# A change to a kernel

A Trainium2 kernel in Tile for eight cores. Each change is traced through the code before it is run; then its result is given, and at the end why.

## The inputs

From the reference program:

~~~python
D_MODEL = 1024
BATCH = 1
SEQ = 512
DEPTH = 1
N_HEADS = 8
HEAD_DIM = 64
N_KV = 2
GQA = N_HEADS // N_KV
CMP_BLOCK = 32
CMP_STRIDE = 16
SLC_BLOCK = 64
N_SLC = 16
WINDOW = 512
Q_BLOCK = 128
SLC_Q_BLOCK = 64
FORCE_SCORE = 1e4
SCALE = 1.0 / math.sqrt(HEAD_DIM)
CONV_WIDTH = D_MODEL
CONV_K = 3
D_FF = 4 * D_MODEL
EPS = 1e-6
NEG_INF = -1e30
QW = N_HEADS * HEAD_DIM
KVW = N_KV * HEAD_DIM
SPLITS = (QW, KVW, KVW, KVW, KVW, KVW, KVW, 3 * N_HEADS,
          CONV_WIDTH, CONV_WIDTH, CONV_WIDTH, D_MODEL, D_MODEL)
PROJ_WIDTH = sum(SPLITS)
SPLIT_POINTS = tuple(int(v) for v in np.cumsum(SPLITS)[:-1])
kernel_name = "hybrid_nsa_shortconv_gated_block"
_drawn_inputs = setup_float32
def setup_float32(seed: int = 0) -> dict:
    key = jax.random.key(0)
    ks = jax.random.split(key, 16)
    nrm = jax.random.normal
    L = DEPTH
    return {
        "x": nrm(ks[0], (BATCH, SEQ, D_MODEL), jnp.float32),
        "norm1_g": 1.0 + 0.1 * nrm(ks[1], (L, D_MODEL), jnp.float32),
        "w_in": nrm(ks[2], (L, D_MODEL, PROJ_WIDTH), jnp.float32) * D_MODEL ** -0.5,
        "q_norm_g": 1.0 + 0.1 * nrm(ks[3], (L, HEAD_DIM), jnp.float32),
        "k_norm_g": 1.0 + 0.1 * nrm(ks[4], (L, 3, HEAD_DIM), jnp.float32),
        "cmp_pos_k": 0.1 * nrm(ks[5], (L, CMP_BLOCK, HEAD_DIM), jnp.float32),
        "cmp_pos_v": 0.1 * nrm(ks[6], (L, CMP_BLOCK, HEAD_DIM), jnp.float32),
        "w_cmp_k": nrm(ks[7], (L, CMP_BLOCK * HEAD_DIM, HEAD_DIM), jnp.float32) * (CMP_BLOCK * HEAD_DIM) ** -0.5,
        "w_cmp_v": nrm(ks[8], (L, CMP_BLOCK * HEAD_DIM, HEAD_DIM), jnp.float32) * (CMP_BLOCK * HEAD_DIM) ** -0.5,
        "conv_w": nrm(ks[9], (L, CONV_K, CONV_WIDTH), jnp.float32) * CONV_K ** -0.5,
        "w_branch_a": nrm(ks[10], (L, QW, D_MODEL), jnp.float32) * QW ** -0.5,
        "w_branch_b": nrm(ks[11], (L, CONV_WIDTH, D_MODEL), jnp.float32) * CONV_WIDTH ** -0.5,
        "w_out": nrm(ks[12], (L, D_MODEL, D_MODEL), jnp.float32) * D_MODEL ** -0.5,
        "norm2_g": 1.0 + 0.1 * nrm(ks[13], (L, D_MODEL), jnp.float32),
        "w_up": nrm(ks[14], (L, D_MODEL, D_FF), jnp.float32) * D_MODEL ** -0.5,
        "w_down": nrm(ks[15], (L, D_FF, D_MODEL), jnp.float32) * D_FF ** -0.5,
    }
def setup_float32(seed=0):
    import zlib
    import numpy as np
    out = dict(_drawn_inputs(seed))
    spreads = {}
    factors = {'q_norm_g': 3.747, 'k_norm_g': 4.887, 'cmp_pos_k': 8.0}
    for name, (base, spread) in spreads.items():
        noise = np.random.default_rng([zlib.crc32(name.encode()), seed]).standard_normal(out[name].shape)
        drawn = base * np.exp(spread * noise) if base else spread * noise
        out[name] = __import__('jax').numpy.asarray(drawn.astype(out[name].dtype))
    for name, factor in factors.items():
        out[name] = (out[name] * factor).astype(out[name].dtype)
    return out
def setup_inputs():
    return {k: jnp.asarray(v).astype(jnp.bfloat16) for k, v in setup_float32(0).items()}
~~~

## The kernel

This version passes the check below. Parts that the changes do not touch are left out, as marked.

~~~python
import numpy as np
from concourse import bass, mybir
from concourse.kernels.custom_comms.operand import DstId, get_peer_info, remote_transfer
from concourse.masks import make_identity
from concourse.libnrt import PhysicalAddress, logical_to_physical_core_id
BF = mybir.dt.bfloat16
F = mybir.dt.float32
ALU = mybir.AluOpType
ACT = mybir.ActivationFunctionType
POOL = mybir.EngineType.Pool
EPS = 1e-6
NEG = -1e30
def input_shard_spec():
    quad = ("core_b", "hbm")
    return {
        "w_branch_a": (None, None, quad),
        "w_branch_b": (None, None, quad),
        "w_out": (None, None, quad),
        "w_up": (None, None, quad),
        "w_down": (None, quad, None),
    }
def rank_addr(arm, r):
    base = arm.logical - arm.logical % 8
    return PhysicalAddress.from_phys(logical_to_physical_core_id(base + r), node_id=arm.node_id_4)
def transfer(arm, r, src, dst, sem, mask=None):
    pa = rank_addr(arm, r)
    reach = get_peer_info(arm.pa, pa).peer_dma_mask
    return remote_transfer(
        dst_ids=[DstId(rid=pa.rid, pnc=pa.pnc)],
        dma_engine_mask=reach if mask is None else mask & reach,
        remote_sem=sem.sem,
        src=src,
        dst=dst,
    )
def a2a_masks(arm):
    masks = {}
    far = [r for r in range(8) if get_peer_info(arm.pa, rank_addr(arm, r)).peer_dma_mask != 0xFFFF]
    near = [r for r in range(8) if r not in far]
    reach = get_peer_info(arm.pa, rank_addr(arm, far[0])).peer_dma_mask
    fe = [e for e in range(16) if reach >> e & 1]
    ne = [e for e in range(16) if e not in fe]
    for n, r in enumerate(far):
        masks[r] = 1 << fe[2 * n] | 1 << fe[2 * n + 1]
    for n, r in enumerate(near):
        masks[r] = 1 << ne[2 * n] | 1 << ne[2 * n + 1]
    return masks
def consts():
    p = np.arange(128)[:, None]
    j = np.arange(512)[None, :] - 384
    d = np.where(j <= p, (j - p).astype(np.float64), NEG)
    t = 128 * np.arange(4)[None, :, None] + np.arange(128)[:, None, None]
    ce = 16 * np.arange(32)[None, None, :] + 31
    dc = np.where((t >= ce) & (ce < 512), -(t - ce).astype(np.float64), NEG).reshape(128, 128)
    slopes = np.broadcast_to(2.0 ** -(np.arange(8) + 1.0)[None, :], (128, 8))
    valid = (np.arange(128) >= 31).astype(np.float64)[:, None]
    return np.concatenate([d, dc, slopes, valid], axis=1).astype(np.float32)
def near_masks(arm, ranks):
    per = 16 // len(ranks)
    return {r: ((1 << per) - 1) << per * n for n, r in enumerate(ranks)}
def kernel(tc, ins, outs):
# ... lines 61 to 65 left out
    NCST = 512 + 128 + 8 + 1
# ... lines 67 to 72 left out
    ) as tf, tc.sbuf_pool(name="th", bufs=4) as th:
        with tc.manual_schedule():
            def T(shape, name, dt=BF, tag=None):
                return sb.tile(shape, dt, name=name, tag=tag or name)
            def TF(name):
                return tf.tile([128, 512], F, name=name, tag="f")
            def TH(name, shape=(128, 512)):
                return th.tile(list(shape), BF, name=name, tag="h")
            def bankS(name, shape=(128, 512), dt=F):
                return pss_.tile(list(shape), dt, name=name, tag="s")
            def bankT(name, shape=(128, 512), dt=F):
                return pst_.tile(list(shape), dt, name=name, tag="t")
            def fill(name, shape=(128, 512), dt=F):
                return psc_.tile(list(shape), dt, name=name, tag="c")
            def bankX(name, shape=(128, 512), dt=F):
                return psx_.tile(list(shape), dt, name=name, tag="x")
            def bankO(name, shape=(128, 512), dt=F):
                return pso_.tile(list(shape), dt, name=name, tag="o")
            nc.scalar.preload_act_table_set("natural_log_exp_and_others")
            ones = T([128, 512], "ones")
            nc.vector.memset(ones[:], 1.0 / 1024)
            warm = fill("warm")
            for _ in range(5):
                nc.tensor.matmul(warm[:], lhsT=ones[:, 0:128], rhs=ones[:], start=True, stop=True)
            def keep_warm(name, src, n):
                w = fill(name)
                p = src.shape[0]
                for _ in range(n):
                    nc.tensor.matmul(w[:], lhsT=ones[0:p, 0:128], rhs=src, start=True, stop=True)
            def rows(ap):
                return ap.rearrange("(k p) n -> p k n", p=128)
            def kvcols(p, b):
                return rows(w_in[:, bass.ds((p // 4) * 64 + (512 + 128 * b), 64)])
            xn = T([128, 4, 1024], "xn")
            gr = T([8, 128], "gr")
# ... lines 108 to 111 left out
            wv = T([128, 8, 152], "wv")
            nc.scalar.dma_start(out=gr[:], in_=ins["norm1_g"][0].rearrange("(k p) -> k p", p=128))
            for t in range(3):
                nc.sync.dma_start(out=xn[:, t, :], in_=x[128 * t : 128 * t + 128, :])
            pidA = nc.scalar.partition_id()
            for s, b in ((2, 2), (3, 4)):
                nc.scalar.dma_start(out=wk[:, :, s, :], in_=kvcols(pidA, b))
            nc.scalar.dma_start(out=wq[:, :, 0, :], in_=rows(w_in[:, bass.ds(pidA * 64, 64)]))
            pid = nc.sync.partition_id()
            nc.sync.dma_start(out=xn[:, 3, :], in_=x[384:512, :])
            pidv = nc.vector.partition_id()
            pidg = nc.gpsimd.partition_id()
            ident = T([128, 128], "ident")
            make_identity(nc, ident[:])
            onef = T([128, 1], "onef", F)
            nc.gpsimd.memset(onef[:], 1.0)
# ... lines 128 to 136 left out
            for s, pn in enumerate(("cmp_pos_k", "cmp_pos_v")):
                nc.gpsimd.dma_start(out=pos[:, 64 * s : 64 * s + 64], in_=ins[pn][0])
            nc.gpsimd.dma_start(out=hr[0:8, :], in_=ins["norm2_g"][0].rearrange("(k p) -> k p", p=128))
            nc.gpsimd.dma_start(out=hr[8:11, :], in_=ins["conv_w"][0][:, bass.ds(pidg * 128, 128)])
            wcmp = T([128, 32, 128], "wcmp")
            nc.gpsimd.memset(wcmp[0:64, :, 64:128], 0.0)
            nc.gpsimd.memset(wcmp[64:128, :, 0:64], 0.0)
            for s, b in ((0, 0), (1, 1)):
                nc.sync.dma_start(out=wk[:, :, s, :], in_=kvcols(pid, b))
            cst = T([128, NCST], "cst", F)
            nc.sync.dma_start(out=cst[:], in_=tab[:])
            for s, (wn, pn) in enumerate((("w_cmp_k", "cmp_pos_k"), ("w_cmp_v", "cmp_pos_v"))):
                h = 64 * s
                nc.sync.dma_start(out=wcmp[h : h + 64, :, h : h + 64], in_=ins[wn][0].rearrange("(l d) o -> d l o", d=64))
            for s, b in enumerate((3, 5)):
                nc.sync.dma_start(out=wv[:, :, 64 * s : 64 * s + 64], in_=kvcols(pid, b))
            nc.sync.dma_start(out=wv[:, :, 128:152], in_=rows(w_in[:, 1280:1304]))
            wcv = T([128, 8, 3, 128], "wcv")
            for b in (1, 0, 2):
                nc.sync.dma_start(out=wcv[:, :, b, :], in_=rows(w_in[:, bass.ds(pid * 128 + (1304 + 1024 * b), 128)]))
            wg = T([128, 2, 8, 256], "wg")
            for b in (1, 0):
                nc.sync.dma_start(out=wg[:, b], in_=rows(w_in[:, bass.ds((pid % 4) * 256 + (4376 + 1024 * b), 256)]))
            wb = T([128, 8, 256], "wb")
            wa = T([128, 4, 256], "wa")
            wo = T([128, 8, 256], "wo")
            wu = T([128, 8, 1024], "wu")
            wd = T([128, 8, 2, 512], "wd")
            u = T([128, 514], "u")
            nc.gpsimd.memset(u[:, 0:2], 0.0)
            vc = T([32, 64], "vc")
            nc.gpsimd.memset(vc[:], 0.0)
            ZT = T([128, 8, 256], "ZT")
            OT = T([128, 4, 256], "OT")
            MX = [T([128, 4, 256], f"MX{c}") for c in range(2)]
            XP = [T([128, 4, 256], f"XP{c}") for c in range(2)]
            DR = [[T([128, 256], f"DR{s}{h}") for h in range(2)] for s in range(4)]
            fin = [T([128, 4, 2, 256], f"fin{h}") for h in range(2)]
            coll = tc.collective(
                replica_groups=[list(range(8))],
                shared_outs=[ZT[:], OT[:], MX[0][:], MX[1][:], XP[0][:], XP[1][:], fin[0][:], fin[1][:]]
                + [DR[s][h][:] for s in (1, 2, 3) for h in range(2)],
                sems=15,
            )
            cc = coll.__enter__()
            semZ, semO, semM0, semM1, semX0, semX1, semF0, semF1, semL, *semD = cc.sems
            def send(transfers, src, block=False):
                engines = 0
                for t in transfers:
                    engines |= t.dma_engine_mask
                cc.remote_dma_fused(transfers, local_sem=semL)
                cc.wait_inc(semL, bin(engines).count("1"), acquire_for_writing=[src], block_collective=block)
            g1f = T([128, 8], "g1f", F)
            svf = T([128, 4], "svf", F)
            hf = T([128, 11], "hf", F)
            gT = bankX("gT", (128, 8), BF)
            nc.tensor.transpose(gT[:], gr[:], ident[0:8, 0:8])
            nc.vector.tensor_copy(g1f[:], gT[:])
            xg = T([128, 8, 512], "xg")
            ssq = T([128, 4], "ssq", F)
            dump = T([128, 1024], "dump")
            ps_k, ps_q = bankS("ps_k"), bankS("ps_q")
            ps_kc = None
            def turn_x(t):
                xt = bankT(f"xt{t}", (128, 8, 128), BF)
                for k in range(8):
                    nc.tensor.transpose(xt[:, k, :], xn[:, t, 128 * k : 128 * k + 128], ident[:])
                nc.vector.tensor_tensor(xg[:, :, 128 * t : 128 * t + 128], xt[:], g1f[:].unsqueeze(2).to_broadcast([128, 8, 128]), ALU.mult)
                nc.scalar.activation(dump[:], xn[:, t, :], ACT.Square, accum_out=ssq[:, t : t + 1])
            def proj(ps, w, t):
                for k in range(8):
                    nc.tensor.matmul(ps[:, 128 * t : 128 * t + 128], lhsT=w(k), rhs=xg[:, k, 128 * t : 128 * t + 128], start=k == 0, stop=k == 7)
# ... lines 209 to 255 left out
            def norm_sum(pn, s2):
                nc.tensor.matmul(pn[:], lhsT=blk[:], rhs=s2[:], start=True, stop=False)
                nc.tensor.matmul(pn[:], lhsT=ones[:, 0:128], rhs=De[:].rearrange("p t q -> p (t q)"), start=False, stop=True)
            def kc_part(ks):
                for k in ks:
                    nc.tensor.matmul(ps_kc[:], lhsT=wk[:, k, 0:2, :], rhs=xg[:, k, :], start=k == 0, stop=k == 7)
# ... lines 262 to 294 left out
            def qk(i, b):
                n = 128 * (i + 1)
                h = 64 * b
                psss[i, b] = bankS(f"pss{i}{b}")
                nc.tensor.matmul(
                    psss[i, b][:, 0:n], lhsT=qn[h : h + 64, 128 * i : 128 * i + 128], rhs=kn[h : h + 64, 0:n], start=True, stop=True
                )
            def smax(i, b):
                n = 128 * (i + 1)
                sss[i, b] = TF(f"ss{i}{b}")
                nc.vector.tensor_tensor_reduce(
                    out=sss[i, b][:, 0:n], in0=psss[i, b][:, 0:n], in1=Bm[:, 512 - n : 512], scale=-1.0, scalar=3e38,
                    op0=ALU.add, op1=ALU.min, accum_out=nms[i][:, b : b + 1],
                )
            def pexp(i, b):
                n = 128 * (i + 1)
                nc.scalar.activation(
                    Ps[i][:, b, :], sss[i, b][:, 0:n], ACT.Exp, bias=nms[i][:, b : b + 1], scale=-1.0, accum_out=la[:, b, i : i + 1]
                )
            psv = {}
            v = T([128, 4, 152], "v")
            def vproj(i):
                if i % 2 == 0:
                    psv[i // 2] = (bankO, fill)[i // 2](f"psv{i // 2}", (128, 2, 152))
                for k in range(8):
                    nc.tensor.matmul(
                        psv[i // 2][:, i % 2, :], lhsT=xg[:, k, 128 * i : 128 * i + 128], rhs=wv[:, k, :], start=k == 0, stop=k == 7
                    )
            def vout(i):
                nc.scalar.activation(v[:, i, :], psv[i // 2][:, i % 2, :], ACT.Copy, scale=rT[:, i : i + 1])
# ... lines 325 to 330 left out
            def turn(i):
                n = 128 * (i + 1)
                ptts[i] = bankT(f"ptt{i}", (128, 2 * n), BF)
                for j in range(2 * (i + 1)):
                    nc.tensor.transpose(
                        ptts[i][:, 128 * j : 128 * j + 128], Ps[i][:].rearrange("p b n -> p (b n)")[:, 128 * j : 128 * j + 128], ident[:]
                    )
                PTs[i] = T([128, 2 * n], f"PT{i}")
            def turn_v(i):
                n = 128 * (i + 1)
                nc.vector.tensor_copy(PTs[i][:, 0:n], ptts[i][:, 0:n])
            def turn_a(i):
                n = 128 * (i + 1)
                nc.scalar.copy(PTs[i][:, n:], ptts[i][:, n:])
            def pv(i):
                for b in range(2):
                    for kt in range(i + 1):
                        j = b * (i + 1) + kt
                        nc.tensor.matmul(
                            pso[:, i, 64 * b : 64 * b + 64], lhsT=PTs[i][:, 128 * j : 128 * j + 128], rhs=v[:, kt, 64 * b : 64 * b + 64],
                            start=kt == 0, stop=kt == i,
                        )
            def combine(*tiles):
                to = {}
                for i in tiles:
                    to[i] = T([128, 64], f"to{i}", F)
                    nc.vector.scalar_tensor_tensor(to[i][:], pso[:, i, 0:64], la[:, 0, i : i + 1], oc[:, i, :], ALU.mult, ALU.add)
                for i in tiles:
                    nc.vector.scalar_tensor_tensor(o_r[:, i, :], pso[:, i, 64:128], la[:, 1, i : i + 1], to[i][:], ALU.mult, ALU.add)
            def turn_o(i):
                otr = bankT(f"otr{i}", (64, 128), BF)
                nc.tensor.transpose(otr[:], o_r[:, i, :], ident[:])
                nc.scalar.copy(oT[:, 128 * i : 128 * i + 128], otr[:])
# ... lines 364 to 370 left out
            def conv(b, ks):
                if ks[0] == 0:
                    pcv[b] = fill(f"pscv{b}")
                for k in ks:
                    nc.tensor.matmul(pcv[b][:], lhsT=wcv[:, k, b, :], rhs=xg[:, k, :], start=k == 0, stop=k == 7)
# ... lines 376 to 387 left out
            AX = mybir.AxisListType.X
# ... lines 389 to 467 left out
            )
            nc.vector.reciprocal(lc[:], lc[:])
            nc.vector.reciprocal(gs[:], gs[:])
            nc.vector.reciprocal(la[:], la[:])
            nc.vector.tensor_tensor(gs[:, 0, 0:1], gs[:, 0, 0:1], cst[:, 648:649], ALU.mult)
            nc.vector.scalar_tensor_tensor(la[:], la[:], 1e30, gs[:, 1:3, :], ALU.min, ALU.mult)
            nc.vector.scalar_tensor_tensor(lc[:], lc[:], 1e30, gs[:, 0, :], ALU.min, ALU.mult)
            pv(2)
            pco = bankX("pco", (128, 4, 64))
            for i in range(4):
                nc.tensor.matmul(pco[:, i, :], lhsT=PTc[:, 128 * i : 128 * i + 128], rhs=vc[:], start=True, stop=True)
            nc.vector.tensor_tensor(oc[:], pco[:], lc[:].unsqueeze(2).to_broadcast([128, 4, 64]), ALU.mult)
            pv(1)
# ... lines 481 to 489 left out
            turn_o(0)
            conv(2, lo4)
            conv(2, hi4)
            qv = pidv % 4
            row0 = (pidv // 4) * 256
            xo = T([128, 8, 256], "xo")
            row0g = (pidg // 4) * 256
            nc.gpsimd.tensor_copy(xo[:], xg[:, :, bass.ds(row0g, 256)])
            for t in range(3):
                nc.gpsimd.tensor_scalar(dg[:, t, :], ident[:], hf[:, 8 + t : 9 + t], None, ALU.mult)
            nc.gpsimd.tensor_tensor(c1r[:], c1[:], r2[:], ALU.mult)
            nc.gpsimd.tensor_tensor(bb[:], b0[:], rB[:], ALU.mult)
            nc.vector.tensor_tensor(u[:, 2:514], pcv[2][:], c1r[:], ALU.mult)
            rBo = T([128, 256], "rBo", F)
            nc.vector.tensor_copy(rBo[:], rB[:, bass.ds(row0, 256)])
            xTq = T([128, 2, 256], "xTq")
            xnq = T([128, 2, 256], "xnq")
            nc.vector.tensor_copy(xnq[:], xn[:, bass.ds((pidv // 4) * 2, 2), bass.ds(qv * 256, 256)])
            xtq = bankX("xtq", (128, 2, 256), BF)
            for ct in range(2):
                for t in range(2):
                    nc.tensor.transpose(xtq[:, ct, 128 * t : 128 * t + 128], xnq[:, t, 128 * ct : 128 * ct + 128], ident[:])
            nc.vector.tensor_copy(xTq[:], xtq[:])
            zero = T([128, 1], "zero", F)
            nc.gpsimd.tensor_scalar(zero[:], la[:, 0, 0:1], 0.0, None, ALU.mult)
            sg, psg, gt = {}, {}, {}
            def gate(b):
                psg[b] = (fill, bankX)[b](f"psg{b}", (128, 2, 256))
                for ct in range(2):
                    for k in range(8):
                        nc.tensor.matmul(psg[b][:, ct, :], lhsT=wg[:, b, k, 128 * ct : 128 * ct + 128], rhs=xo[:, k, :], start=k == 0, stop=k == 7)
            def gate_out(b):
                gt[b] = TH(f"gt{b}", (128, 2, 256))
                nc.vector.tensor_tensor(gt[b][:], psg[b][:], rBo[:].unsqueeze(1).to_broadcast([128, 2, 256]), ALU.mult)
                sg[b] = T([128, 2, 256], f"sg{b}")
                nc.scalar.activation(sg[b][:], gt[b][:], ACT.Sigmoid, bias=zero[:])
            gate(1)
            psy = fill("psy")
            for t in range(3):
                nc.tensor.matmul(psy[:], lhsT=dg[:, t, :], rhs=u[:, t : t + 512], start=t == 0, stop=t == 2)
            nc.vector.tensor_tensor(zT[:], psy[:], bb[:], ALU.mult)
            gate_out(1)
            gate(0)
            gate_out(0)
            for half in (1, 0):
                for arm in tc.SwitchCoreId([POOL], n=128):
                    me = arm.logical % 8
                    masks = a2a_masks(arm)
                    h = 64 * (me % 2)
                    send(
                        [
                            transfer(arm, r, oT[:, 256 * half : 256 * half + 256], OT[h : h + 64, me // 2, :], semO, masks[r])
                            for r in range(4 * half, 4 * half + 4)
                        ],
                        oT[:],
                    )
            for arm in tc.SwitchCoreId([POOL], n=128):
                me = arm.logical % 8
                masks = a2a_masks(arm)
                send([transfer(arm, r, zT[:, 256 * (r // 4) : 256 * (r // 4) + 256], ZT[:, me, :], semZ, masks[r]) for r in range(8)], zT[:])
            nc.gpsimd.tensor_copy(wu[0:1, 4:7:2, 0], zT[0:1, 0:2])
            nc.sync.dma_start(out=wb[:], in_=rows(ins["w_branch_b"][0]))
            nc.sync.dma_start(out=wa[:], in_=rows(ins["w_branch_a"][0]))
            nc.sync.dma_start(out=wo[:], in_=rows(ins["w_out"][0]))
            cc.wait_inc(semZ, 16, acquire=[ZT[:]])
            cc.wait_inc(semO, 16, acquire=[OT[:]])
            def load_wu(k):
                nc.sync.dma_start(out=wu[:, k : k + 2, :], in_=rows(ins["w_up"][0][128 * k : 128 * k + 256, :]))
            def load_wd(h):
                for n in range(2):
                    cofs = (1 - pid % 2) * 512 if n == 0 else (pid % 2) * 512
                    nc.sync.dma_start(
                        out=wd[:, h : h + 4, n, :], in_=rows(ins["w_down"][0][128 * h : 128 * h + 512, bass.ds(cofs, 512)])
                    )
            for k in range(0, 8, 2):
                load_wu(k)
            psB = fill("psB", (128, 2, 256))
            for ct in range(2):
                for k in range(8):
                    nc.tensor.matmul(psB[:, ct, :], lhsT=wb[:, k, 128 * ct : 128 * ct + 128], rhs=ZT[:, k, :], start=k == 0, stop=k == 7)
            mb = T([128, 2, 256], "mb")
            nc.vector.tensor_tensor(mb[:], psB[:], sg[1][:], ALU.mult)
            def gather(src, dst, sem):
                for arm in tc.SwitchCoreId([POOL], n=128):
                    me = arm.logical % 8
                    quad = [me - me % 4 + s for s in range(4)]
                    masks = near_masks(arm, quad)
                    send([transfer(arm, r, src, dst[:, me % 4], sem, masks[r]) for r in quad], src)
            ma = T([128, 2, 256], "ma")
            mxs = T([128, 2, 256], "mxs")
            for ct in range(2):
                psA = bankS(f"psA{ct}", (128, 256))
                for k in range(4):
                    nc.tensor.matmul(psA[:], lhsT=wa[:, k, 128 * ct : 128 * ct + 128], rhs=OT[:, k, :], start=k == 0, stop=k == 3)
                nc.vector.tensor_tensor(ma[:, ct], psA[:], sg[0][:, ct], ALU.mult)
                nc.vector.tensor_tensor(mxs[:, ct], ma[:, ct], mb[:, ct], ALU.add)
                gather(mxs[:, ct], MX[ct], (semM0, semM1)[ct])
            for k in range(4):
                nc.vector.tensor_scalar(wu[:, k, :], wu[:, k, :], hf[:, k : k + 1], None, ALU.mult)
            nc.gpsimd.tensor_copy(wd[0:1, 0, :, 0], mxs[0:1, 1, 0:2])
            load_wd(0)
            cc.wait_inc(semM0, 16, acquire=[MX[0][:]])
            cc.wait_inc(semM1, 16, acquire=[MX[1][:]])
            keep_warm("warm2", mxs[:].rearrange("p c r -> p (c r)"), 6)
            psY = [bankS(f"psY{ct}", (128, 256)) for ct in range(2)]
            xq = T([128, 2, 256], "xq")
            for ci in range(2):
                for ct in range(2):
                    for m in range(4):
                        nc.tensor.matmul(
                            psY[ct][:], lhsT=wo[:, 2 * m + ci, 128 * ct : 128 * ct + 128], rhs=MX[ci][:, m, :],
                            start=ci == 0 and m == 0, stop=ci == 1 and m == 3,
                        )
            for ct in range(2):
                nc.vector.tensor_tensor(xq[:, ct], psY[ct][:], xTq[:, ct], ALU.add)
                gather(xq[:, ct], XP[ct], (semX0, semX1)[ct])
            for k in range(4, 8):
                nc.vector.tensor_scalar(wu[:, k, :], wu[:, k, :], hf[:, k : k + 1], None, ALU.mult)
            nc.gpsimd.tensor_copy(wd[0:1, 4, :, 0], xq[0:1, 1, 0:2])
            load_wd(4)
            cc.wait_inc(semX0, 16, acquire=[XP[0][:]])
            cc.wait_inc(semX1, 16, acquire=[XP[1][:]])
            keep_warm("warm3", xq[:].rearrange("p c r -> p (c r)"), 6)
            own = (qv // 2) * 128
            oth = (1 - qv // 2) * 128
            hid = T([128, 8, 2, 128], "hid")
            order = [2 * m for m in range(4)] + [2 * m + 1 for m in range(4)]
            for f in range(4):
                psU = (bankS if f % 2 else bankT)(f"psU{f}", (128, 2, 256))
                for c2 in range(2):
                    ft = 2 * f + c2
                    for k in order:
                        nc.tensor.matmul(psU[:, c2, :], lhsT=wu[:, k, 128 * ft : 128 * ft + 128], rhs=XP[k % 2][:, k // 2, :], start=k == 0, stop=k == 7)
                if f == 1:
                    sq2 = T([128, 2, 2, 4, 128], "sq2")
                    for c in range(2):
                        for s, o in ((0, oth), (1, own)):
                            nc.vector.tensor_tensor(sq2[:, s, c], XP[c][:, :, bass.ds(o, 128)], XP[c][:, :, bass.ds(o, 128)], ALU.mult)
                    xpo = T([128, 2, 2, 128], "xpo")
                    for c in range(2):
                        nc.vector.tensor_copy(xpo[:, :, c, :], XP[c][:, bass.ds((qv % 2) * 2, 2), bass.ds(own, 128)])
                if f == 2:
                    psR = bankO("psR", (128, 2))
                    for s in range(2):
                        for k in range(8):
                            nc.tensor.matmul(psR[:, s : s + 1], lhsT=sq2[:, s, k % 2, k // 2, :], rhs=ones[:, 0:1], start=k == 0, stop=k == 7)
                    pxr = bankX("pxr", (128, 512), BF)
                    for c4 in range(4):
                        nc.tensor.transpose(pxr[:, 128 * c4 : 128 * c4 + 128], xpo[:, c4 // 2, c4 % 2, :], ident[:])
                    rr = T([128, 2], "rr", F)
                    nc.vector.tensor_scalar(rr[:], psR[:], EPS, None, ALU.add)
                    nc.vector.reciprocal(rr[:], rr[:])
                    xr = T([128, 512], "xr", F)
                    nc.vector.tensor_copy(xr[:], pxr[:])
                rl = TH(f"rl{f}", (128, 2, 256))
                nc.scalar.activation(rl[:], psU[:], ACT.Relu)
                for s, o in ((0, oth), (1, own)):
                    nc.vector.tensor_tensor(hid[:, 2 * f : 2 * f + 2, s, :], rl[:, :, bass.ds(o, 128)], rl[:, :, bass.ds(o, 128)], ALU.mult)
            combo = {3: (0, 0), 2: (0, 1), 1: (1, 0), 0: (1, 1)}
            def down(s, hc, bank):
                slot, n = combo[s]
                psD = bank(f"psD{s}{hc}", (128, 256))
                for ft in range(8):
                    nc.tensor.matmul(psD[:], lhsT=hid[:, ft, slot, :], rhs=wd[:, ft, n, 256 * hc : 256 * hc + 256], start=ft == 0, stop=ft == 7)
                return psD
            banks = [bankS, bankT, fill]
            for j, (s, hc) in enumerate(((3, 0), (2, 0), (1, 0), (3, 1), (2, 1), (1, 1))):
                psD = down(s, hc, banks[j % 3])
                slot = combo[s][0]
                dsd = T([128, 256], f"dsd{s}{hc}")
                if j % 2:
                    nc.scalar.activation(dsd[:], psD[:], ACT.Copy, scale=rr[:, slot : slot + 1])
                else:
                    nc.vector.tensor_scalar(dsd[:], psD[:], rr[:, slot : slot + 1], None, ALU.mult)
                for arm in tc.SwitchCoreId([POOL], n=128):
                    me = arm.logical % 8
                    send([transfer(arm, me ^ s, dsd[:], DR[s][hc][:], semD[j])], dsd[:])
            psD0 = [down(0, hc, bankS) for hc in range(2)]
            fo = T([128, 512], "fo")
            for s in (3, 2):
                for hc in range(2):
                    cs = slice(256 * hc, 256 * hc + 256)
                    cc.wait_inc(semD[3 - s + 3 * hc], 16, acquire=[DR[s][hc][:]])
                    nc.vector.tensor_tensor(xr[:, cs], xr[:, cs], DR[s][hc][:], ALU.add)
            for hc in range(2):
                cs = slice(256 * hc, 256 * hc + 256)
                nc.vector.scalar_tensor_tensor(xr[:, cs], psD0[hc][:], rr[:, 1:2], xr[:, cs], ALU.mult, ALU.add)
                cc.wait_inc(semD[2 + 3 * hc], 16, acquire=[DR[1][hc][:]])
                nc.vector.tensor_tensor(fo[:, cs], xr[:, cs], DR[1][hc][:], ALU.add)
                for arm in tc.SwitchCoreId([POOL], n=128):
                    me = arm.logical % 8
                    reach = get_peer_info(arm.pa, rank_addr(arm, 0)).peer_dma_mask
                    eng = [e for e in range(16) if reach >> e & 1][:8]
                    send([transfer(arm, 0, fo[:, cs], fin[hc][:, me // 2, me % 2, :], (semF0, semF1)[hc], sum(1 << e for e in eng))], fo[:], block=hc == 1)
            for arm in tc.SwitchCoreId([POOL, mybir.EngineType.SP], n=128):
                if arm.logical % 8 == 0:
                    for hc in range(2):
                        cc.wait_inc((semF0, semF1)[hc], 64, acquire=[fin[hc][:]])
                        for c in range(2):
                            c0 = 512 * c + 256 * hc
                            nc.sync.dma_start(out=out[:, c0 : c0 + 256].rearrange("(g p) n -> p g n", p=128), in_=fin[hc][:, :, c, :])
            coll.__exit__(None, None, None)
~~~

## The check

Each version is built for the chip and then run in the instruction-level simulator with its race detector on. The run must end, and the outputs must be finite and agree with the reference within bounds. A version can fail by a data race, a semaphore race, a deadlock, NaN or inf, wrong values, a read of memory that it has not written, or a refusal by the build. The simulator fills memory that was never written with NaN and refuses most reads of bytes that still belong to an earlier tile. Tile gives a tile its slot at its first write; tiles of one tag take their slots in the order in which the code first writes them, while other ready work may be reordered; a deadlock over slots is found when the kernel is built.

## Change 1, to the kernel above

~~~diff
--- before.py
+++ after.py
@@ -98,7 +98,7 @@
                 w = fill(name)
                 p = src.shape[0]
                 for _ in range(n):
-                    nc.tensor.matmul(w[:], lhsT=ones[0:p, 0:128], rhs=src, start=True, stop=True)
+                    nc.tensor.matmul(w[:, 0 : src.shape[1]], lhsT=ones[0:p, 0:128], rhs=src, start=True, stop=True)
             def rows(ap):
                 return ap.rearrange("(k p) n -> p k n", p=128)
             def kvcols(p, b):
@@ -161,17 +161,17 @@
             wa = T([128, 4, 256], "wa")
             wo = T([128, 8, 256], "wo")
             wu = T([128, 8, 1024], "wu")
-            wd = T([128, 8, 2, 512], "wd")
+            wd = T([128, 8, 4, 256], "wd")
             u = T([128, 514], "u")
             nc.gpsimd.memset(u[:, 0:2], 0.0)
             vc = T([32, 64], "vc")
             nc.gpsimd.memset(vc[:], 0.0)
             ZT = T([128, 8, 256], "ZT")
             OT = T([128, 4, 256], "OT")
-            MX = [T([128, 4, 256], f"MX{c}") for c in range(2)]
-            XP = [T([128, 4, 256], f"XP{c}") for c in range(2)]
+            MX = [T([128, 4, 2, 128], f"MX{c}") for c in range(2)]
+            XP = [T([128, 4, 2, 128], f"XP{c}") for c in range(2)]
             DR = [[T([128, 256], f"DR{s}{h}") for h in range(2)] for s in range(4)]
-            fin = [T([128, 4, 2, 256], f"fin{h}") for h in range(2)]
+            fin = [T([128, 2, 4, 256], f"fin{h}") for h in range(2)]
             coll = tc.collective(
                 replica_groups=[list(range(8))],
                 shared_outs=[ZT[:], OT[:], MX[0][:], MX[1][:], XP[0][:], XP[1][:], fin[0][:], fin[1][:]]
@@ -490,8 +490,6 @@
             turn_o(0)
             conv(2, lo4)
             conv(2, hi4)
-            qv = pidv % 4
-            row0 = (pidv // 4) * 256
             xo = T([128, 8, 256], "xo")
             row0g = (pidg // 4) * 256
             nc.gpsimd.tensor_copy(xo[:], xg[:, :, bass.ds(row0g, 256)])
@@ -500,21 +498,23 @@
             nc.gpsimd.tensor_tensor(c1r[:], c1[:], r2[:], ALU.mult)
             nc.gpsimd.tensor_tensor(bb[:], b0[:], rB[:], ALU.mult)
             nc.vector.tensor_tensor(u[:, 2:514], pcv[2][:], c1r[:], ALU.mult)
+            qv = pidv % 4
+            row0 = (pidv // 4) * 256
             rBo = T([128, 256], "rBo", F)
             nc.vector.tensor_copy(rBo[:], rB[:, bass.ds(row0, 256)])
-            xTq = T([128, 2, 256], "xTq")
+            xTq = T([128, 2, 2, 128], "xTq")
             xnq = T([128, 2, 256], "xnq")
             nc.vector.tensor_copy(xnq[:], xn[:, bass.ds((pidv // 4) * 2, 2), bass.ds(qv * 256, 256)])
-            xtq = bankX("xtq", (128, 2, 256), BF)
-            for ct in range(2):
-                for t in range(2):
-                    nc.tensor.transpose(xtq[:, ct, 128 * t : 128 * t + 128], xnq[:, t, 128 * ct : 128 * ct + 128], ident[:])
+            xtq = bankX("xtq", (128, 2, 2, 128), BF)
+            for t in range(2):
+                for ct in range(2):
+                    nc.tensor.transpose(xtq[:, t, ct, :], xnq[:, t, 128 * ct : 128 * ct + 128], ident[:])
             nc.vector.tensor_copy(xTq[:], xtq[:])
             zero = T([128, 1], "zero", F)
             nc.gpsimd.tensor_scalar(zero[:], la[:, 0, 0:1], 0.0, None, ALU.mult)
             sg, psg, gt = {}, {}, {}
             def gate(b):
-                psg[b] = (fill, bankX)[b](f"psg{b}", (128, 2, 256))
+                psg[b] = (bankS, bankX)[b](f"psg{b}", (128, 2, 256))
                 for ct in range(2):
                     for k in range(8):
                         nc.tensor.matmul(psg[b][:, ct, :], lhsT=wg[:, b, k, 128 * ct : 128 * ct + 128], rhs=xo[:, k, :], start=k == 0, stop=k == 7)
@@ -523,31 +523,28 @@
                 nc.vector.tensor_tensor(gt[b][:], psg[b][:], rBo[:].unsqueeze(1).to_broadcast([128, 2, 256]), ALU.mult)
                 sg[b] = T([128, 2, 256], f"sg{b}")
                 nc.scalar.activation(sg[b][:], gt[b][:], ACT.Sigmoid, bias=zero[:])
-            gate(1)
             psy = fill("psy")
             for t in range(3):
                 nc.tensor.matmul(psy[:], lhsT=dg[:, t, :], rhs=u[:, t : t + 512], start=t == 0, stop=t == 2)
             nc.vector.tensor_tensor(zT[:], psy[:], bb[:], ALU.mult)
+            gate(1)
             gate_out(1)
             gate(0)
             gate_out(0)
-            for half in (1, 0):
-                for arm in tc.SwitchCoreId([POOL], n=128):
-                    me = arm.logical % 8
-                    masks = a2a_masks(arm)
-                    h = 64 * (me % 2)
-                    send(
-                        [
-                            transfer(arm, r, oT[:, 256 * half : 256 * half + 256], OT[h : h + 64, me // 2, :], semO, masks[r])
-                            for r in range(4 * half, 4 * half + 4)
-                        ],
-                        oT[:],
-                    )
             for arm in tc.SwitchCoreId([POOL], n=128):
                 me = arm.logical % 8
                 masks = a2a_masks(arm)
                 send([transfer(arm, r, zT[:, 256 * (r // 4) : 256 * (r // 4) + 256], ZT[:, me, :], semZ, masks[r]) for r in range(8)], zT[:])
+            for arm in tc.SwitchCoreId([POOL], n=128):
+                me = arm.logical % 8
+                masks = a2a_masks(arm)
+                h = 64 * (me % 2)
+                send(
+                    [transfer(arm, r, oT[:, 256 * (r // 4) : 256 * (r // 4) + 256], OT[h : h + 64, me // 2, :], semO, masks[r]) for r in range(8)],
+                    oT[:],
+                )
             nc.gpsimd.tensor_copy(wu[0:1, 4:7:2, 0], zT[0:1, 0:2])
+            nc.gpsimd.tensor_copy(wd[0:1, 0, :, 0], zT[0:1, 0:4])
             nc.sync.dma_start(out=wb[:], in_=rows(ins["w_branch_b"][0]))
             nc.sync.dma_start(out=wa[:], in_=rows(ins["w_branch_a"][0]))
             nc.sync.dma_start(out=wo[:], in_=rows(ins["w_out"][0]))
@@ -555,137 +552,153 @@
             cc.wait_inc(semO, 16, acquire=[OT[:]])
             def load_wu(k):
                 nc.sync.dma_start(out=wu[:, k : k + 2, :], in_=rows(ins["w_up"][0][128 * k : 128 * k + 256, :]))
+            qs = pid % 4
+            flip = {0: qs, 1: (pid + 1 + 2 * (pid % 2)) % 4, 2: (pid + 2) % 4, 3: (3 + 3 * qs) % 4}
             def load_wd(h):
-                for n in range(2):
-                    cofs = (1 - pid % 2) * 512 if n == 0 else (pid % 2) * 512
+                for s in range(4):
                     nc.sync.dma_start(
-                        out=wd[:, h : h + 4, n, :], in_=rows(ins["w_down"][0][128 * h : 128 * h + 512, bass.ds(cofs, 512)])
+                        out=wd[:, h : h + 4, s, :], in_=rows(ins["w_down"][0][128 * h : 128 * h + 512, bass.ds(flip[s] * 256, 256)])
                     )
             for k in range(0, 8, 2):
                 load_wu(k)
-            psB = fill("psB", (128, 2, 256))
-            for ct in range(2):
-                for k in range(8):
-                    nc.tensor.matmul(psB[:, ct, :], lhsT=wb[:, k, 128 * ct : 128 * ct + 128], rhs=ZT[:, k, :], start=k == 0, stop=k == 7)
-            mb = T([128, 2, 256], "mb")
-            nc.vector.tensor_tensor(mb[:], psB[:], sg[1][:], ALU.mult)
+            load_wd(0)
+            for k in range(8):
+                nc.vector.tensor_scalar(wu[:, k, :], wu[:, k, :], hf[:, k : k + 1], None, ALU.mult)
             def gather(src, dst, sem):
                 for arm in tc.SwitchCoreId([POOL], n=128):
                     me = arm.logical % 8
                     quad = [me - me % 4 + s for s in range(4)]
                     masks = near_masks(arm, quad)
                     send([transfer(arm, r, src, dst[:, me % 4], sem, masks[r]) for r in quad], src)
-            ma = T([128, 2, 256], "ma")
-            mxs = T([128, 2, 256], "mxs")
-            for ct in range(2):
-                psA = bankS(f"psA{ct}", (128, 256))
-                for k in range(4):
-                    nc.tensor.matmul(psA[:], lhsT=wa[:, k, 128 * ct : 128 * ct + 128], rhs=OT[:, k, :], start=k == 0, stop=k == 3)
-                nc.vector.tensor_tensor(ma[:, ct], psA[:], sg[0][:, ct], ALU.mult)
-                nc.vector.tensor_tensor(mxs[:, ct], ma[:, ct], mb[:, ct], ALU.add)
-                gather(mxs[:, ct], MX[ct], (semM0, semM1)[ct])
-            for k in range(4):
-                nc.vector.tensor_scalar(wu[:, k, :], wu[:, k, :], hf[:, k : k + 1], None, ALU.mult)
-            nc.gpsimd.tensor_copy(wd[0:1, 0, :, 0], mxs[0:1, 1, 0:2])
-            load_wd(0)
-            cc.wait_inc(semM0, 16, acquire=[MX[0][:]])
-            cc.wait_inc(semM1, 16, acquire=[MX[1][:]])
-            keep_warm("warm2", mxs[:].rearrange("p c r -> p (c r)"), 6)
-            psY = [bankS(f"psY{ct}", (128, 256)) for ct in range(2)]
-            xq = T([128, 2, 256], "xq")
-            for ci in range(2):
+            ma = T([128, 2, 2, 128], "ma")
+            mb = T([128, 2, 2, 128], "mb")
+            mxs = T([128, 2, 2, 128], "mxs")
+            psB, psA = {}, {}
+            def branch_b(t):
+                psB[t] = bankT(f"psB{t}", (128, 2, 128))
+                for ct in range(2):
+                    for k in range(8):
+                        nc.tensor.matmul(
+                            psB[t][:, ct, :], lhsT=wb[:, k, 128 * ct : 128 * ct + 128], rhs=ZT[:, k, 128 * t : 128 * t + 128],
+                            start=k == 0, stop=k == 7,
+                        )
+                nc.vector.tensor_tensor(mb[:, t], psB[t][:], sg[1][:, :, 128 * t : 128 * t + 128], ALU.mult)
+            def branch_a(t):
+                psA[t] = bankS(f"psA{t}", (128, 2, 128))
+                for ct in range(2):
+                    for k in range(4):
+                        nc.tensor.matmul(
+                            psA[t][:, ct, :], lhsT=wa[:, k, 128 * ct : 128 * ct + 128], rhs=OT[:, k, 128 * t : 128 * t + 128],
+                            start=k == 0, stop=k == 3,
+                        )
+                nc.vector.tensor_tensor(ma[:, t], psA[t][:], sg[0][:, :, 128 * t : 128 * t + 128], ALU.mult)
+                nc.vector.tensor_tensor(mxs[:, t], ma[:, t], mb[:, t], ALU.add)
+                gather(mxs[:, t], MX[t], (semM0, semM1)[t])
+            branch_b(0)
+            branch_a(0)
+            branch_b(1)
+            branch_a(1)
+            for t in range(2):
+                cc.wait_inc((semM0, semM1)[t], 16, acquire=[MX[t][:]])
+            keep_warm("warm2", mxs[:, 0].rearrange("p c r -> p (c r)"), 5)
+            xq = T([128, 2, 2, 128], "xq")
+            for t in range(2):
+                psY = (fill, bankX)[t](f"psY{t}", (128, 2, 128))
                 for ct in range(2):
                     for m in range(4):
+                        for ci in range(2):
+                            nc.tensor.matmul(
+                                psY[:, ct, :], lhsT=wo[:, 2 * m + ci, 128 * ct : 128 * ct + 128], rhs=MX[t][:, m, ci, :],
+                                start=m == 0 and ci == 0, stop=m == 3 and ci == 1,
+                            )
+                nc.vector.tensor_tensor(xq[:, t], psY[:], xTq[:, t], ALU.add)
+                gather(xq[:, t], XP[t], (semX0, semX1)[t])
+            nc.gpsimd.tensor_copy(wd[0:1, 4, :, 0], xq[0:1, 1, 0, 0:4])
+            load_wd(4)
+            for t in range(2):
+                cc.wait_inc((semX0, semX1)[t], 16, acquire=[XP[t][:]])
+            pxr = bankO("pxr", (128, 2, 256), BF)
+            xr = T([128, 2, 256], "xr", F)
+            for t in range(2):
+                for ct in range(2):
+                    nc.tensor.transpose(pxr[:, t, 128 * ct : 128 * ct + 128], xq[:, t, ct, :], ident[:])
+            nc.vector.tensor_copy(xr[:], pxr[:])
+            keep_warm("warm3", xq[:, 0].rearrange("p c r -> p (c r)"), 5)
+            hid = T([128, 2, 8, 128], "hid")
+            sq2 = T([128, 2, 4, 2, 128], "sq2")
+            rr = T([128, 2], "rr", F)
+            def up(t, f):
+                psU = (bankT, bankS)[t](f"psU{t}{f}", (128, 4, 128))
+                for c4 in range(4):
+                    ft = 4 * f + c4
+                    for k in range(8):
                         nc.tensor.matmul(
-                            psY[ct][:], lhsT=wo[:, 2 * m + ci, 128 * ct : 128 * ct + 128], rhs=MX[ci][:, m, :],
-                            start=ci == 0 and m == 0, stop=ci == 1 and m == 3,
+                            psU[:, c4, :], lhsT=wu[:, k, 128 * ft : 128 * ft + 128], rhs=XP[t][:, k // 2, k % 2, :], start=k == 0, stop=k == 7
                         )
-            for ct in range(2):
-                nc.vector.tensor_tensor(xq[:, ct], psY[ct][:], xTq[:, ct], ALU.add)
-                gather(xq[:, ct], XP[ct], (semX0, semX1)[ct])
-            for k in range(4, 8):
-                nc.vector.tensor_scalar(wu[:, k, :], wu[:, k, :], hf[:, k : k + 1], None, ALU.mult)
-            nc.gpsimd.tensor_copy(wd[0:1, 4, :, 0], xq[0:1, 1, 0:2])
-            load_wd(4)
-            cc.wait_inc(semX0, 16, acquire=[XP[0][:]])
-            cc.wait_inc(semX1, 16, acquire=[XP[1][:]])
-            keep_warm("warm3", xq[:].rearrange("p c r -> p (c r)"), 6)
-            own = (qv // 2) * 128
-            oth = (1 - qv // 2) * 128
-            hid = T([128, 8, 2, 128], "hid")
-            order = [2 * m for m in range(4)] + [2 * m + 1 for m in range(4)]
-            for f in range(4):
-                psU = (bankS if f % 2 else bankT)(f"psU{f}", (128, 2, 256))
-                for c2 in range(2):
-                    ft = 2 * f + c2
-                    for k in order:
-                        nc.tensor.matmul(psU[:, c2, :], lhsT=wu[:, k, 128 * ft : 128 * ft + 128], rhs=XP[k % 2][:, k // 2, :], start=k == 0, stop=k == 7)
-                if f == 1:
-                    sq2 = T([128, 2, 2, 4, 128], "sq2")
-                    for c in range(2):
-                        for s, o in ((0, oth), (1, own)):
-                            nc.vector.tensor_tensor(sq2[:, s, c], XP[c][:, :, bass.ds(o, 128)], XP[c][:, :, bass.ds(o, 128)], ALU.mult)
-                    xpo = T([128, 2, 2, 128], "xpo")
-                    for c in range(2):
-                        nc.vector.tensor_copy(xpo[:, :, c, :], XP[c][:, bass.ds((qv % 2) * 2, 2), bass.ds(own, 128)])
-                if f == 2:
-                    psR = bankO("psR", (128, 2))
-                    for s in range(2):
-                        for k in range(8):
-                            nc.tensor.matmul(psR[:, s : s + 1], lhsT=sq2[:, s, k % 2, k // 2, :], rhs=ones[:, 0:1], start=k == 0, stop=k == 7)
-                    pxr = bankX("pxr", (128, 512), BF)
-                    for c4 in range(4):
-                        nc.tensor.transpose(pxr[:, 128 * c4 : 128 * c4 + 128], xpo[:, c4 // 2, c4 % 2, :], ident[:])
-                    rr = T([128, 2], "rr", F)
-                    nc.vector.tensor_scalar(rr[:], psR[:], EPS, None, ALU.add)
-                    nc.vector.reciprocal(rr[:], rr[:])
-                    xr = T([128, 512], "xr", F)
-                    nc.vector.tensor_copy(xr[:], pxr[:])
-                rl = TH(f"rl{f}", (128, 2, 256))
+                rl = TH(f"rl{t}{f}", (128, 4, 128))
                 nc.scalar.activation(rl[:], psU[:], ACT.Relu)
-                for s, o in ((0, oth), (1, own)):
-                    nc.vector.tensor_tensor(hid[:, 2 * f : 2 * f + 2, s, :], rl[:, :, bass.ds(o, 128)], rl[:, :, bass.ds(o, 128)], ALU.mult)
-            combo = {3: (0, 0), 2: (0, 1), 1: (1, 0), 0: (1, 1)}
-            def down(s, hc, bank):
-                slot, n = combo[s]
-                psD = bank(f"psD{s}{hc}", (128, 256))
+                nc.vector.tensor_tensor(hid[:, t, 4 * f : 4 * f + 4, :], rl[:], rl[:], ALU.mult)
+            def row_scale(t):
+                nc.vector.tensor_tensor(sq2[:, t], XP[t][:], XP[t][:], ALU.mult)
+                psR = bankX(f"psR{t}", (128, 1))
+                for k in range(8):
+                    nc.tensor.matmul(psR[:], lhsT=sq2[:, t, k // 2, k % 2, :], rhs=ones[:, 0:1], start=k == 0, stop=k == 7)
+                nc.vector.tensor_scalar(rr[:, t : t + 1], psR[:], EPS, None, ALU.add)
+                nc.vector.reciprocal(rr[:, t : t + 1], rr[:, t : t + 1])
+            banks = [bankS, bankT, fill]
+            count = [0]
+            def down(t, s):
+                psD = banks[count[0] % 3](f"psD{t}{s}", (128, 256))
+                count[0] += 1
                 for ft in range(8):
-                    nc.tensor.matmul(psD[:], lhsT=hid[:, ft, slot, :], rhs=wd[:, ft, n, 256 * hc : 256 * hc + 256], start=ft == 0, stop=ft == 7)
+                    nc.tensor.matmul(psD[:], lhsT=hid[:, t, ft, :], rhs=wd[:, ft, s, :], start=ft == 0, stop=ft == 7)
                 return psD
-            banks = [bankS, bankT, fill]
-            for j, (s, hc) in enumerate(((3, 0), (2, 0), (1, 0), (3, 1), (2, 1), (1, 1))):
-                psD = down(s, hc, banks[j % 3])
-                slot = combo[s][0]
-                dsd = T([128, 256], f"dsd{s}{hc}")
-                if j % 2:
-                    nc.scalar.activation(dsd[:], psD[:], ACT.Copy, scale=rr[:, slot : slot + 1])
+            def down_send(t, s):
+                psD = down(t, s)
+                dsd = T([128, 256], f"dsd{t}{s}")
+                if s % 2:
+                    nc.vector.tensor_scalar(dsd[:], psD[:], rr[:, t : t + 1], None, ALU.mult)
                 else:
-                    nc.vector.tensor_scalar(dsd[:], psD[:], rr[:, slot : slot + 1], None, ALU.mult)
+                    nc.scalar.activation(dsd[:], psD[:], ACT.Copy, scale=rr[:, t : t + 1])
                 for arm in tc.SwitchCoreId([POOL], n=128):
                     me = arm.logical % 8
-                    send([transfer(arm, me ^ s, dsd[:], DR[s][hc][:], semD[j])], dsd[:])
-            psD0 = [down(0, hc, bankS) for hc in range(2)]
-            fo = T([128, 512], "fo")
-            for s in (3, 2):
-                for hc in range(2):
-                    cs = slice(256 * hc, 256 * hc + 256)
-                    cc.wait_inc(semD[3 - s + 3 * hc], 16, acquire=[DR[s][hc][:]])
-                    nc.vector.tensor_tensor(xr[:, cs], xr[:, cs], DR[s][hc][:], ALU.add)
-            for hc in range(2):
-                cs = slice(256 * hc, 256 * hc + 256)
-                nc.vector.scalar_tensor_tensor(xr[:, cs], psD0[hc][:], rr[:, 1:2], xr[:, cs], ALU.mult, ALU.add)
-                cc.wait_inc(semD[2 + 3 * hc], 16, acquire=[DR[1][hc][:]])
-                nc.vector.tensor_tensor(fo[:, cs], xr[:, cs], DR[1][hc][:], ALU.add)
+                    send([transfer(arm, me ^ s, dsd[:], DR[s][t][:], semD[3 * t + 3 - s])], dsd[:])
+            fo = T([128, 2, 256], "fo")
+            def reduce_in(t, s):
+                cc.wait_inc(semD[3 * t + 3 - s], 16, acquire=[DR[s][t][:]])
+                nc.vector.tensor_tensor(xr[:, t, :], xr[:, t, :], DR[s][t][:], ALU.add)
+            def finish(t, psD0):
+                nc.vector.scalar_tensor_tensor(fo[:, t, :], psD0[:], rr[:, t : t + 1], xr[:, t, :], ALU.mult, ALU.add)
                 for arm in tc.SwitchCoreId([POOL], n=128):
                     me = arm.logical % 8
                     reach = get_peer_info(arm.pa, rank_addr(arm, 0)).peer_dma_mask
                     eng = [e for e in range(16) if reach >> e & 1][:8]
-                    send([transfer(arm, 0, fo[:, cs], fin[hc][:, me // 2, me % 2, :], (semF0, semF1)[hc], sum(1 << e for e in eng))], fo[:], block=hc == 1)
+                    send([transfer(arm, 0, fo[:, t, :], fin[t][:, me // 4, me % 4, :], (semF0, semF1)[t], sum(1 << e for e in eng))], fo[:], block=t == 1)
+            up(0, 0)
+            up(0, 1)
+            row_scale(0)
+            up(1, 0)
+            row_scale(1)
+            up(1, 1)
+            for s in (3, 2, 1):
+                down_send(0, s)
+            psD00 = down(0, 0)
+            reduce_in(0, 3)
+            reduce_in(0, 2)
+            down_send(1, 3)
+            reduce_in(0, 1)
+            finish(0, psD00)
+            down_send(1, 2)
+            down_send(1, 1)
+            psD10 = down(1, 0)
+            for s in (3, 2, 1):
+                reduce_in(1, s)
+            finish(1, psD10)
             for arm in tc.SwitchCoreId([POOL, mybir.EngineType.SP], n=128):
                 if arm.logical % 8 == 0:
-                    for hc in range(2):
-                        cc.wait_inc((semF0, semF1)[hc], 64, acquire=[fin[hc][:]])
-                        for c in range(2):
-                            c0 = 512 * c + 256 * hc
-                            nc.sync.dma_start(out=out[:, c0 : c0 + 256].rearrange("(g p) n -> p g n", p=128), in_=fin[hc][:, :, c, :])
+                    for t in range(2):
+                        cc.wait_inc((semF0, semF1)[t], 64, acquire=[fin[t][:]])
+                        for g in range(2):
+                            r0 = 256 * g + 128 * t
+                            nc.sync.dma_start(out=out[r0 : r0 + 128, :], in_=fin[t][:, g].rearrange("p q n -> p (q n)"))
             coll.__exit__(None, None, None)
~~~

### Trace

1. Hunks, in order.
- `keep_warm` writes `w[:, 0 : src.shape[1]]` instead of the full bank.
- `wd` becomes [128,8,4,256]; `MX`, `XP` become [128,4,2,128]; `fin` becomes [128,2,4,256].
- `qv`, `row0` move below the `u` write; `xTq`, `xtq` become token-block major.
- `psg[0]` moves from tag "c" to "s"; `gate(1)` follows `psy`.
- The Z send goes first; the two O sends become one of eight transfers.
- A Pool copy seeds `wd[0:1, 0, :, 0]` from `zT`; `load_wd(0)` and all `wu` scaling move up; `flip` picks columns.
- Branches, out-projection, up, down and final reduction are split by token block t instead of channel half; `semM`, `semX`, `semD`, `semF` are indexed by t.
- Core 0 stores whole rows.

2. `keep_warm`. The two printed calls pass `mxs[:, 0].rearrange("p c r -> p (c r)")` and the same view of `xq`. These are [128,256], so the output is `w[:, 0:256]`, matching rhs. `mxs[:, 0]` is contiguous, so the merge is legal. Earlier callers, if any, lie in left-out lines and cannot be checked.

3. Sizes. `wd` is 8·4·256 = 8192 elements, as before (8·2·512). `MX`, `XP`, `fin`, `hid`, `sq2` and `xr` keep their element counts, six `dsd` tiles remain, and `xpo` disappears. SBUF does not grow.

4. `xTq`. `xnq[:, t, 128*ct:...]` holds tokens of block t of the core's half and channels 256q+128ct. The transpose puts channels on partitions in `xtq[:, t, ct, :]`. Four writes of 128 bf16 fill 1 KiB; each starts on a 4-byte boundary with even length, which the Trainium skill's PSUM page requires for a transpose of 2-byte elements. All of `xtq` is written before the copy.

5. Could `psg0` in tag "s" wait for ever? Its predecessors are `pss` tiles, read by `smax`, plus any in left-out lines. The next "s" tile is `psA0`, after `gate_out(0)` has read `psg0`. Besides `psg0` its reader reads only `rBo`, written earlier. "x" goes `pco`, `xtq`, `psg1`, `psY1`, `psR0`, `psR1`, each read before the next is written. Even one slot per tag suffices for these.

6. Sends. Z: eight transfers with two engines each, so each receiver gets 8·2 = 16 on `semZ`. O: previously each half sent to four ranks with the same masks; now r = 0..7 in one call. Each receiver still gets one transfer from each of eight senders: 16, matching `wait_inc(semO, 16`. Source columns `256 * (r // 4)` agree with the old half for r. Local count: the masks are disjoint, 16 bits, and `send` counts bits of the union. Destination `OT[h:h+64, me//2, :]` is [64,256], equal to the source.

7. Prefetch marker. `wd[0:1, 0, :, 0]` is [1,4] and `zT[0:1, 0:4]` is [1,4]; both lie in SBUF, legal on Pool. Later `load_wd(0)` overwrites those four bytes' places, s = 0..3 each covering its column, ordered by Tile as overlapping writes. `xq[0:1, 1, 0, 0:4]` is also [1,4].

8. `flip`, run for q = 0,1,2,3. s=1: (q+1+2(q%2))%4 gives 1,0,3,2. s=2: 2,3,0,1. s=3: (3+3q)%4 gives 3,2,1,0. s=0: q. So `flip[s]` is q xor s. For cores 4..7, pid replaces q in s=1,2, and 4 vanishes under %4. The largest offset is 3·256, ending at 1024. The DMA destination `wd[:, h:h+4, s, :]` is [128,4,256]; the source is 512 rows as [128,4,256]. Both h=0 and h=4 are loaded.

9. `wu` scaling on VectorE now precedes the branches. Does it wait on something behind it? Its data come from `load_wu`, whose loads for k = 4 and 6 need the Pool copy from `zT`; `zT` was written earlier on VectorE. `load_wd(0)` comes behind `load_wu` on the same issuing engine. No return path to VectorE appears.

10. Branches. For t=0, `psB[0][:, ct, :]` uses `ZT[:, k, 0:128]`, eight terms each; the ct groups close one after another, so the second start's clearing of bits harms no open group. The multiply takes one PSUM operand and `sg[1][:, :, 0:128]`, [128,2,128]. `branch_a` needs `ma[:, t]` and `mb[:, t]`, and `branch_b(t)` precedes it. t=1 uses columns 128..255.

11. Gather. `dst[:, me % 4]` is [128,2,128] like `mxs[:, t]`. Four senders with four engines give 16. `psY` uses `wo[:, 2m+ci]` with `MX[t][:, m, ci, :]`; channel 256m+128ci is row block 2m+ci, so the contraction matches. m=0,ci=0 starts and m=3,ci=1 stops. `xq[:, t]` adds `xTq[:, t]` with the same [ct, token] layout.

12. Residual. `pxr[:, t, 128ct:...]` receives `xq[:, t, ct, :]` transposed, giving tokens by the core's own 256 columns. The old version selected 512 of the gathered columns; the new own block is one quarter of the columns for both t, total 512 per partition. `pxr` takes "o" in place of `psR`; `pso` has been read by `combine` by then.

13. Up. `up(t, f)` covers ft = 4f+c4, 0..7 over f=0,1; `XP[t][:, k//2, k%2, :]` is channel block k. `psU` is 4·128 fp32, exactly one 2 KiB bank. `hid[:, t, 4f:4f+4, :]` is filled before `down(t, ...)`. `row_scale(t)` averages all eight channel blocks with ones of 1/1024 and writes `rr[:, t]` before any `dsd` of that t. The scale 1/(ms+EPS) multiplies squared relu output, as before.

14. Down banks by count: (0,3) S, (0,2) T, (0,1) C, psD00 S, (1,3) T, (1,2) C, (1,1) S, psD10 T. With one S slot, (1,1) waits for `finish(0)`, which waits on peers' t=0 sends only. Those peers issue all three before any reduction, so no cycle between cores. `down_send(1,3)` stands between `reduce_in(0,2)` and `reduce_in(0,1)`; its T slot is free once `dsd02` is made.

15. Semaphores: 3t+3-s gives 0,1,2 for t=0 and 3,4,5 for t=1, six entries; 9+6 = 15. Sender s to `me ^ s` writes `DR[s][t]`, and the receiver's sender at distance s is unique. Columns sent are q^s, the receiver's own. Each `DR[s][t]` with s = 1, 2, 3 is written once.

16. Could finishing t=1 overwrite a live source? `finish(1)` writes `fo[:, 1, :]`, disjoint from `fo[:, 0, :]`, and the send passes `fo[:]` to the local wait. `fin[t][:, me // 4, me % 4, :]` gives eight disjoint slots; 8 senders × 8 engines = 64, the waited value.

17. Store. `fin[t][:, g]` as [128,1024] goes to rows 256g+128t: 0,256 for t=0; 128,384 for t=1. All 512 rows are covered once.

18. Weighing. No fault was found in printed lines. The riskiest new access is the peer exchange of `DR[s][t]` with `flip`; the xor table in step 8 and index 3t+3-s in step 15 close it. The remaining risk lies in left-out pool sizes and earlier `keep_warm` callers. The forecast is a pass.

Verdict before the run: it passes the check (chance of passing: 84 in 100).

### Result

The version failed with a semaphore race.

~~~text
concourse.bass_interp.WorkerRaceCondition: Worker process crashed during simulation: 1 (exit code 1), 2 (exit code 1), 3 (exit code 1), 4 (exit code 1)
Worker 1 raised bass_rust.SemaphoreRace: DVE (I-10531) waits for semaphore $109 collective_8_88 >= 168, which can be met by Pool (I-793) (incremented it to 16), Pool (I-1050) (incremented it to 32), Pool (I-1362) (incremented it to 48), Pool (I-1648) (incremented it to 64), Pool (I-1932) (incremented it to 80), Pool (I-2207) (incremented it to 96), Pool (I-2667) (incremented it to 112), Pool (I-2935) (incremented it to 128), Pool (I-3203) (incremented it to 144), Pool (I-3484) (incremented it to 160), Pool (I-3744) (incremented it to 168) and also by Pool (I-1362) (incremented it to 48), Pool  [cut]
(The other workers' errors are in this exception's `raised`, and on stderr.)
~~~

## Trying a fix

Worker 1's message names a DVE wait for `collective_8_88` >= 168. Recounted from `send`, this is `semL`: Z and O give 32, four gathers 96, three t=0 down sends 144, `down_send(1, 3)` 160, and `finish(0)` with eight engines 168. `finish(0)` passes `fo[:]` as the buffer held for writing, so the VectorE write of `fo[:, 1, :]` in `finish(1)` waits for 168. Now `down_send(1, 2)` and `down_send(1, 1)` stand between the two; their increments are ordered neither after that wait nor after the counted ones, so they can fill the count. The list of alternatives is cut. A repair can remove this needless wait, count those sends, or order their increments after the wait or after the counted ones. Naming only the slice that is sent removes it and keeps the order of work. The gathers already name slices, and no printed line writes `oT`, `zT` or a `dsd` tile after its send.

~~~diff
--- before.py
+++ after.py
@@ -674,5 +674,5 @@
                     reach = get_peer_info(arm.pa, rank_addr(arm, 0)).peer_dma_mask
                     eng = [e for e in range(16) if reach >> e & 1][:8]
-                    send([transfer(arm, 0, fo[:, t, :], fin[t][:, me // 4, me % 4, :], (semF0, semF1)[t], sum(1 << e for e in eng))], fo[:], block=t == 1)
+                    send([transfer(arm, 0, fo[:, t, :], fin[t][:, me // 4, me % 4, :], (semF0, semF1)[t], sum(1 << e for e in eng))], fo[:, t, :], block=t == 1)
             up(0, 0)
             up(0, 1)
~~~

The write of `fo[:, 1, :]` touches no byte of `fo[:, 0, :]`, so it no longer waits on `semL`. The blocking wait of the last send counts every local increment, 208 on worker 1, and none comes later. Counts and space are unchanged. The main risk is overlap being judged by whole tile; a wrong value or a race hidden behind this late stop is a smaller one. Chance of passing: 86 in 100.

The patched version passed the check.

The run confirms that naming `fo[:, t, :]` ends the race; the patched version was not run on a chip. The patch cures the fault: the unneeded wait is gone, and the remaining blocking wait needs all increments. It gives up no overlap and no part of the change. No other printed send needs mending. The other hunks ran only together, so none of them is proven alone.

## Why change 1 failed

The message shows the rule for sends: a send's increment that a wait did not count must be ordered after the wait, or after the increments that the wait counted; otherwise a different set can meet the wait. A send adds such a wait for every later write to the range it acquires, even to bytes it does not read. Before the change the two final sends stood together, after all six `dsd` sends, so every increment announced by then was needed.

On a chip the early wait would let VectorE write only `fo[:, 1, :]`, bytes the pending send does not read, so only the checker objects (not run).

The trace in hindsight. Step 16 went wrong. It quoted the facts, that `fo[:, 1, :]` is disjoint and "the send passes `fo[:]` to the local wait", and stopped at the overwrite question. It assumed disjoint bytes end the matter, though the acquired range is the whole `fo`. No step totalled `semL`: step 6 counted one send's bits and step 15 only `semD`. Listing the sends in call order would have shown two of them between `finish(0, psD00)` and `finish(1, psD10)`.

Step 18's "No fault was found" falls with it. Two slips change no conclusion: step 7 calls four bf16 elements, eight bytes, "four bytes", and step 5 leaves the printed `ps_k` and `ps_q` out of the earlier "s" tiles.

To carry over. When sends sharing one local semaphore are reordered, list its running total and find each later write to an acquired range; a send issued between the announcement and that write can let other increments meet the wait, unless its increments are ordered after the wait or after the counted ones. Where that happens and the write touches no byte of the slice sent, acquire only that slice.
